# A change to a kernel

A Trainium2 kernel in raw Bass. Each change is traced through the code before it is run; then its result is given, and at the end why.

## The inputs

From the reference program:

~~~python
D_MODEL = 2048
BATCH = 1
SEQ = 256
DEPTH = 1
DEC_BATCH = 8
DEC_SEQ = 8
PAST_LEN = 2048
PAGE_SIZE = 128
LRU_WIDTH = D_MODEL // 2
LRU_BLOCKS = 16
LRU_BLOCK = LRU_WIDTH // LRU_BLOCKS
LRU_C = 8.0
CONV_WIDTH = 4
DN_HEAD_DIM = 128
DN_HEADS = (D_MODEL // 2) // DN_HEAD_DIM
DN_DK = DN_HEAD_DIM
DN_DV = DN_HEAD_DIM
DN_QK = DN_HEADS * DN_DK
DN_VW = DN_HEADS * DN_DV
DN_CHUNK = 64
POOL_WIDTH = D_MODEL // 2
POOL_WINDOWS = (2, 4, 8, 16)
POOL_GROUPS = 4
POOL_GROUP = POOL_WIDTH // POOL_GROUPS
POOL_BUF = 15
D_FF = 4 * D_MODEL
EPS = 1e-6
IN_SPLITS = (LRU_WIDTH, LRU_WIDTH, DN_QK, DN_QK, DN_VW, DN_VW, DN_HEADS, DN_HEADS, POOL_WIDTH, D_MODEL, D_MODEL, D_MODEL)
D_IN = sum(IN_SPLITS)
kernel_name = 'hybrid_rglru_deltanet_pool_step'
~~~

The reference program's inputs, by name, type and shape:

~~~text
x_prompt: float32 [1, 256, 2048]
x_sample: float32 [8, 8, 2048]
state_lru_h: float32 [1, 8, 1024]
state_lru_conv: float32 [1, 8, 3, 1024]
state_dn_s: float32 [1, 8, 8, 128, 128]
state_dn_conv: float32 [1, 8, 3, 3072]
state_pool: float32 [1, 8, 15, 1024]
norm_mix: float32 [1, 2048]
w_in: float32 [1, 2048, 13328]
lru_conv_w: float32 [1, 4, 1024]
lru_conv_b: float32 [1, 1024]
lru_gate_a_w: float32 [1, 16, 64, 64]
lru_gate_a_b: float32 [1, 1024]
lru_gate_x_w: float32 [1, 16, 64, 64]
lru_gate_x_b: float32 [1, 1024]
lru_lambda: float32 [1, 1024]
dn_conv_w: float32 [1, 4, 3072]
dn_a_log: float32 [1, 8]
dn_dt_bias: float32 [1, 8]
dn_norm_w: float32 [1, 128]
pool_w: float32 [1, 4, 256, 256]
pool_scale: float32 [1, 1024]
w_br_lru: float32 [1, 1024, 2048]
w_br_dn: float32 [1, 1024, 2048]
w_br_pool: float32 [1, 1024, 2048]
w_out: float32 [1, 2048, 2048]
norm_mlp: float32 [1, 2048]
w_up: float32 [1, 2048, 8192]
w_down: float32 [1, 8192, 2048]
norm_final: float32 [2048]
~~~

## The kernel

This version passes the check below. Parts that the changes do not touch are left out, as marked.

~~~python
from contextlib import ExitStack
import numpy as np
import concourse.bass as bass
from concourse import mybir
ALU = mybir.AluOpType
ACT = mybir.ActivationFunctionType
F32 = mybir.dt.float32
F32R = mybir.dt.float32r
P = 128
D = 2048
NP, DB, DT = 256, 8, 8
NS = DB * DT
N = NP + NS
# ... lines 14 to 19 left out
GROUPS, GW_ = 4, 256
EPS = 1e-6
XL0, GL0, Q0, BA0 = 0, W, 2 * W, 6 * W
Z0 = 5 * W
U0 = 6 * W + 2 * HEADS
# ... lines 25 to 30 stand in the diff
C_DNW = C_CB + 5 * KW
C_ALOG, C_DTB = C_DNW + 1, C_DNW + 2
NPAR = C_DNW + 3
RING, BANKS = 6, 4
TILE = 4 * 256
# ... lines 36 to 45 left out
class Chain:
    def __init__(self, eng, sem):
        self.eng, self.sem, self.n, self.loop = eng, sem, 0, None
    def link(self, ins):
        ins.then_inc(self.sem, 1)
        self.n += 1
        if self.loop is None:
            self.eng.wait_ge(self.sem, self.n)
        else:
            it, start, first, per = self.loop
            self.eng.wait_ge(self.sem, it * per + (self.n - first * per))
    def enter(self, it, first, per):
        assert self.loop is None
        self.loop = (it, self.n, first, per)
    def leave(self, times, name):
        _, start, _, per = self.loop
        assert self.n - start == per, (name, self.n - start)
        self.n, self.loop = start + times * per, None
def cols(t, index, width, lo=0, n=None, rows=P):
    n = width if n is None else n
    if isinstance(index, int):
        return t[0:rows, index * width + lo:index * width + lo + n]
    return t[0:rows, bass.ds(index * width + lo, n)]
def build(nc, A):
    with ExitStack() as ctx:
        place = [(nc.sbuf_base + 31) // 32 * 32]
        def sb(name, n, dt=F32):
            t = nc.alloc_sbuf_tensor_at(name, [P, n], dt, offset=place[0])
            place[0] += (4 * n + 31) // 32 * 32
            return t
        at_raw = place[0]
        RAW, HI = sb("raw", RING * TILE), sb("hi", RING * TILE, F32R)
        LO = nc.alloc_sbuf_tensor_at("lo", [P, RING * TILE], F32R, offset=at_raw)
        XH, XL = sb("x_hi", KD * N, F32R), sb("x_lo", KD * N, F32R)
        OH, OL = sb("o_hi", KW * N, F32R), sb("o_lo", KW * N, F32R)
        MG = sb("merged", KD * N)
        at_qkv = place[0]
        QKV = sb("qkv", 24 * N)
        SCR = sb("scratch", 24 * N)
        at_end = place[0]
        MH = nc.alloc_sbuf_tensor_at("merged_hi", [P, KD * N], F32R, offset=at_qkv + 4 * KD * N)
        ML = nc.alloc_sbuf_tensor_at("merged_lo", [P, KD * N], F32R, offset=at_qkv + 8 * KD * N)
        assert at_qkv + 12 * KD * N == at_end
        X2 = QKV[:, 0:KD * N]
        V0 = 16 * N
        PRM = sb("params", NPAR)
        R = sb("rms_scale", N)
        GS = sb("gate", 2 * N)
        RN, BG = sb("qk_scale_rows", N), sb("beta_gamma_rows", N)
# ... lines 95 to 102 stand in the diff
        SELW = sb("sample_tokens", P)
        BM = sb("batch_mask", DB)
        LH0, LHO = sb("lru_h0", KW * DB), sb("lru_h_out", KW * (DB + 1))
        NSP = sb("lru_rate", KW)
        RC = sb("pool_recip", GROUPS * 16)
        F16 = sb("pool_first", 32)
        SMALL = sb("small", 4)
# ... lines 110 to 112 left out
        def scr(lo, n, rows=P):
            return SCR[0:rows, lo:lo + n]
        CI, CO, PAD = scr(0, CT * 24), scr(768, CT * 27), [scr(1632, 347), scr(1984, 347)]
# ... lines 116 to 121 stand in the diff
        HR = nc.alloc_sbuf_tensor_at("head_rows", [P, 2 * N], F32R, offset=at_qkv + 4 * 24 * N)
        RM = [HR[:, 0:N], HR[:, N:2 * N]]
        WX = scr(2 * N, 4 * P, NS)
        VT, XX, YY = scr(2 * N, N), scr(3 * N, N), scr(4 * N, N)
        o = 5 * N + 64
        XT, KT, QT, KB, EG, WK1, QG1, WQS, DTM, LT, QKD = (
            scr(o, N), scr(o + N, N), scr(o + 2 * N, N), scr(o + 3 * N, N), scr(o + 4 * N, N),
            scr(o + 5 * N, P), scr(o + 5 * N + P, P), scr(o + 5 * N + 2 * P, 32 * DB), scr(o + 7 * N, N), scr(o + 8 * N, N), scr(o + 9 * N, N))
        o += 10 * N
# ... lines 131 to 136 stand in the diff
        DD = scr(2730, 2 * N)
        PW = scr(3370, GROUPS * 2 * GW_)
        PI, PO = scr(5418, KW * DB * PB), scr(6378, KW * (DB + 1) * PB)
        ZT, O1 = scr(0, 2 * N), scr(2 * N, 2 * N)
        RO = scr(4 * N, N, 16)
        ZR = nc.alloc_sbuf_tensor_at("z_rows", [P, 2 * N], F32R, offset=at_qkv + 4 * 29 * N)
        ZRM = [ZR[:, 0:N], ZR[:, N:2 * N]]
        OSQ = scr(7 * N, 8 * N)
        OV, OT = scr(7 * N, N, 16), scr(8 * N, N, 16)
        RT = [scr(15 * N, N), scr(16 * N, N)]
        HF = scr(0, 2 * N)
        T0, T1, T2 = RT[0], RT[1], scr(17 * N, N)
        SQB, TOK = QKV[:, 16 * N:18 * N], scr(18 * N, 5 * 4)
        tokens = ((P, 0), (P, P), (NS, 2 * P))
        MB = [ctx.enter_context(nc.psum_tensor(f"main{i}", [P, 512], F32)) for i in range(4)]
        AX = [ctx.enter_context(nc.psum_tensor(f"aux{i}", [P, 512], F32)) for i in range(4)]
# ... lines 153 to 169 left out
            "gw_loaded", "gates_psum", "gate_tanh", "log_a_ready", "a_ready", "one_minus_a2", "root_ready",
            "h_ready", "lho_copied", "gelu_sq", "gelu_in", "gelu_tanh"))
        of_ready, ohi_ready, o_ready = sem("of_ready"), sem("ohi_ready"), sem("o_ready")
# ... lines 173 to 182 stand in the diff
            "pool_loaded", "pool_prefix", "pool_tail", "pool_d", "pool_psum"))
        osq_ready, o_ss_psum, ro_ready, zm_ready, zb_psum, zr_tanh = map(sem, (
            "o_sq", "o_ss_psum", "o_scale_rows", "z_rows", "z_bcast", "z_tanh"))
# ... lines 186 to 195 left out
        def _(sp):
# ... lines 197 to 199 left out
            def load(n0, per, it, j, w, row, col):
# ... lines 201 to 204 left out
                rows = w[row:row + 512] if isinstance(row, int) else w[bass.ds(row, 512)]
                src = rows[:, col:col + 256] if isinstance(col, int) else rows[:, bass.ds(col, 256)]
# ... lines 207 to 252 left out
            for it in range(0, 4):
                gated(it, GPD_N, "dn")
# ... lines 255 to 269 left out
        def _(pool):
            ch = Chain(pool, pool_step)
            pool.memset(ones[:], 1.0).then_inc(ones_ready, 1)
            def select(t, pattern, base, mult, op=ALU.is_ge, fill=0.0):
                ch.link(pool.affine_select(out=t, in_=t, compare_op=op, fill=fill, base=base,
                                           pattern=pattern, channel_multiplier=mult))
            pool.memset(EONE[:], 0.0)
            pool.memset(PAD[0][:, 0:CW - 1], 0.0)
            pool.memset(PAD[1][:, 0:CW - 1], 0.0)
# ... lines 279 to 285 stand in the diff
            pool.memset(ID2[:], 0.0)
            pool.memset(SELW[:], 0.0)
            pool.memset(SEG, 1.0)
# ... lines 289 to 291 left out
            ch.link(pool.memset(F16[:], 0.0))
            pool.memset(EONE[:, 15:16], 1.0)
            ch.link(pool.memset(SELS[0:8, 0:P].bitcast(F32), 1.0))
            ch.link(pool.memset(SELS[32:40, 0:P].bitcast(F32), 1.0))
# ... lines 296 to 301 left out
            select(ident[:], [[-1, P]], 0, 1, ALU.not_equal, 1.0)
            select(SMALL[:, 1:2], [[0, 1]], -HEADS, 1)
            for c in range(2):
                select(MASKI[:, c * P:(c + 1) * P], [[1, P]], 0, -1)
            select(MASKI[:, NP:N], [[1, NS]], 0, -1)
            select(MASKI[:, NP:N], [[-DT, DB], [0, DT]], 0, 1)
            select(MASKI[:, NP:N], [[DT, DB], [0, DT]], DT - 1, -1)
            select(BM[:], [[-DT, DB]], 0, 1)
# ... lines 310 to 316 stand in the diff
                select(m, [[0, nb], [-1, 2 * s]], s - 1, 0)
            def add_squares(i):
                pool.wait_ge(sqx_ready, i + 1)
                ins = pool.tensor_tensor(QKV[:, 0:2 * N], QKV[:, 0:2 * N], QKV[:, 2 * i * N:2 * (i + 1) * N], ALU.add)
                if i == 5:
                    ins.then_inc(sqx_pool, 1)
                else:
                    ch.link(ins)
# ... lines 325 to 329 left out
            add_squares(3)
            level_mask(1)
            add_squares(4)
# ... lines 333 to 341 stand in the diff
            ch.link(pool.tensor_tensor(BM[0:NS, 0:4], BM[0:NS, 0:4], BM[0:NS, 4:8], ALU.add))
            for r in (0, 32):
                ins = pool.tensor_scalar(SELS[r:r + 16, P:2 * P], SELS[r:r + 16, 0:P].bitcast(F32), -1.0, 1.0,
                                         ALU.mult, ALU.add)
                ch.link(ins)
                ins = pool.tensor_tensor(ID2[r:r + 16, :], ident[r:r + 16, r:r + 8], ident[r:r + 16, r + 8:r + 16],
                                         ALU.add)
                if r == 0:
                    ch.link(ins)
# ... lines 351 to 353 left out
            def history(strip, strips_done, ct, evac):
                if strips_done is not None:
# ... lines 356 to 398 left out
            def head(h, following):
# ... lines 400 to 402 left out
                pool.tensor_tensor(DTM, DTM, MASKI[:], ALU.mult).then_inc(dtm_ready, 1)
                pool.wait_ge(khat_ready, h + 1)
                pool.wait_ge(vt_ready, h + 1)
                pool.tensor_tensor(QG1, QT[:, P:2 * P], EG[:, P:2 * P], ALU.mult)
                pool.tensor_tensor(samples_of(WQS, DT), samples_of(QT[:, NP:N], 0), samples_of(EG[:, NP:N], 0),
                                   ALU.mult).then_inc(qg_ready, 1)
                if following:
                    rows(h + 1).then_inc(rm_ready, 1)
                pool.wait_ge(dn_done, h + 1)
# ... lines 412 to 421 stand in the diff
            def clear_decay():
                ch.link(pool.memset(DTM, 0.0))
                pool.sem_inc(rm_ready, 1)
            def half(h0):
                ch.link(pool.memset(WQS, 0.0))
# ... lines 427 to 442 left out
            ch.link(pool.memset(ups[:, :, 0:PB], 0.0))
# ... lines 444 to 507 left out
        def qkv_steps(rms, silu, rows):
# ... lines 509 to 511 left out
            for i, part in enumerate((0, 1, 6, 2, 4, 5)):
# ... lines 513 to 517 left out
        def dn_place(k, peeled):
            if peeled:
                after = (0, 6, 11, 14, 17, 21, 24, 28, 30, 33, 35, 38, 40, 43, 45, 48, 51, 54, 59)[k]
                return 5 + after // 8, after % 8
            if k < 6:
                return ((1, 7), (2, 5), (3, 7), (4, 2), (4, 5), (4, 7))[k]
# ... lines 524 to 530 stand in the diff
            return steps
        @block.scalar
        def _(act):
            ch = Chain(act, act_step)
# ... lines 535 to 549 left out
            for g in range(4):
# ... lines 551 to 559 left out
                for i in (2 * g, 2 * g + 1):
                    act.activation(QKV[:, 2 * i * N:2 * (i + 1) * N], MG[:, 2 * i * N:2 * (i + 1) * N],
# ... lines 562 to 565 left out
            def row_scalars(part):
# ... lines 567 to 577 left out
                if part == 3:
                    act.wait_ge(row_cols, 1)
                    for c, n in enumerate((P, P, NS)):
# ... lines 581 to 589 left out
            def qk_squares(i):
# ... lines 591 to 593 left out
                for r in range(4 * i, 4 * i + 4):
                    if r >= 8:
                        act.wait_ge(sq_used, 1 + r - 7)
                    act.activation(SQ8[:, r % 8 * N:(r % 8 + 1) * N], QKV[:, r * N:(r + 1) * N],
# ... lines 598 to 648 left out
            def dn_step(h, k):
                if k == 0:
                    act.wait_ge(bc_psum, h + 1)
                    act.wait_ge(dt_ready, h + 1)
                    act.activation(DTM, DTM, ACT.Exp).then_inc(dt_exp, 1)
                    act.activation(EG, AX[2][:, 0:N], ACT.Exp)
                    act.activation(VT, cols(QKV, h, N, V0), ACT.Copy).then_inc(vt_ready, 1)
                elif k == 1:
# ... lines 657 to 666 left out
                    ins.then_inc(tok_scaled, 1)
                elif k == 15:
                    act.wait_ge(uw_psum, h + 1)
# ... lines 670 to 673 left out
                    act.activation(WK1, AX[1][:, P:2 * P], ACT.Copy, scale=-1.0).then_inc(w0_ready, 1)
                elif k == 16:
                    act.wait_ge(s1_psum, h + 1)
                    act.activation(S1, AX[2][:, 0:P], ACT.Copy).then_inc(s1_ready, 1)
            def gated(it, n0, t0, h0, after):
                if it == 0:
                    own = {8: [lambda: gate(0, 0, t0, 0)], 10: [lambda: dn_step(h0, 0)], 11: [lambda: dn_step(h0, 1)]}
                else:
                    own = joined({8: [lambda: gate(it, 0, t0, 0)]}, dn_steps(dn_step, it + h0, False))
# ... lines 683 to 699 left out
            def o_squares():
                act.wait_ge(dn_done, HEADS)
                act.activation(OSQ, QKV[:, V0:V0 + 8 * N], ACT.Square).then_inc(osq_ready, 1)
# ... lines 703 to 768 left out
        def _(dve):
            ch = Chain(dve, dve_step)
            link = ch.link
            dve.sem_inc(lo_ready, RING)
            dve.sem_inc(evacuated, BANKS)
            def tt(out, a, b, op):
                return dve.tensor_tensor(out, a, b, op)
# ... lines 776 to 780 left out
            def split(n0, per, it, j):
# ... lines 782 to 784 left out
                tt(LO[:, t], RAW[:, t], HI[:, t].bitcast(F32), ALU.subtract).then_inc(lo_ready, 1)
            def tile_done(n0, per, it, j):
                dve.wait_ge(tile_used, it * per + (n0 + j + 1 + RING))
            def rsqrt(n, ss, t0, t1, t2, out, inv_n, rows_scale=None, more=()):
# ... lines 789 to 791 left out
                dve.sem_inc(var_ready, 1)
# ... lines 793 to 806 left out
            for g in range(4):
                split(0, 8, 0, 2 * g)
                for k in range(4 * g, 4 * g + 4):
                    dve.wait_ge(xhi_ready, k + 1)
                    c = slice(k * N, (k + 1) * N)
                    stt(XL[:, c], MG[:, c], PRM[:, C_MIX + k:C_MIX + k + 1], XH[:, c].bitcast(F32),
                        ALU.mult, ALU.subtract).then_inc(xlo_ready, 1)
# ... lines 814 to 818 left out
            tt(QKV[:, 0:N], QKV[:, 0:N], QKV[:, N:2 * N], ALU.add).then_inc(sqx_sum, 1)
# ... lines 820 to 855 left out
            def silu(strip):
# ... lines 857 to 862 left out
                stt(cols(QKV, strip, 2 * N), TH, 1.0, CV, ALU.add, ALU.mult).then_inc(qkv_ready, 1)
# ... lines 864 to 867 left out
            def row_scalars(part):
# ... lines 869 to 877 left out
                elif part == 1:
# ... lines 879 to 881 left out
                    dve.sem_inc(row_c, 1)
# ... lines 883 to 888 left out
                elif part == 2:
# ... lines 890 to 899 left out
                    dve.sem_inc(row_e, 1)
# ... lines 901 to 905 left out
                elif part == 5:
# ... lines 907 to 915 left out
                    dve.sem_inc(row_g, 1)
                elif part == 3:
# ... lines 918 to 921 left out
                    dve.sem_inc(row_cols, 1)
# ... lines 923 to 927 left out
            def row_norms():
# ... lines 929 to 932 left out
                dve.sem_inc(row_beg, 1)
# ... lines 934 to 944 left out
            def lru_step(it, k):
# ... lines 946 to 955 left out
                elif k == 2:
                    dve.wait_ge(root_ready, it + 1)
                    link(stt(TI, TR, 0.5, TI, ALU.mult, ALU.mult))
                    for m in range(2):
                        first = slice(m * N + NP, (m + 1) * N, DT)
# ... lines 961 to 963 left out
                    for m in range(2):
                        first = slice(m * N + NP, (m + 1) * N, DT)
# ... lines 966 to 968 left out
                    for m in range(2):
                        c = slice(m * N, (m + 1) * N)
                        ins = dve.tensor_tensor_scan(TR[:, c], AA[:, c], TI[:, c], 0.0, ALU.mult, ALU.add)
                    ins.then_inc(h_ready, 1)
                elif k == 3:
# ... lines 974 to 976 left out
                elif k == 4:
# ... lines 978 to 980 left out
                elif k == 5:
                    dve.wait_ge(gth_ready, it + 1)
                    link(stt(GL, GQ[it], 1.0, GL, ALU.add, ALU.mult))
                elif k == 6:
                    dve.wait_ge(h_ready, it + 1)
                    stt(GL, TR, 0.5, GL, ALU.mult, ALU.mult).then_inc(of_ready, 1)
                else:
                    dve.wait_ge(ohi_ready, it + 1)
                    tt(cols(OL, it, 2 * N), GL, cols(OH, it, 2 * N).bitcast(F32), ALU.subtract).then_inc(o_ready, 1)
# ... lines 990 to 1005 left out
            def merge(n0, t0, g0, it, s, branch):
# ... lines 1007 to 1020 left out
                ins.then_inc(merged_ready, 1)
                dve.wait_ge(mhi_ready, it * 2 + (s + 1))
# ... lines 1023 to 1029 stand in the diff
                    for c, (n, lo, hi) in enumerate(((P, 0, P), (P, P, 2 * P), (NS, NP, N))):
                        ins = ts(DTM[0:n, lo:hi], AX[2][0:n, lo:hi], cols(COL, h, 1, c * 56 + 8, 1, n),
                                 ALU.subtract, 0.0, ALU.min)
                    ins.then_inc(dt_ready, 1)
                    link(tt(KT, cols(QKV, h, N, 8 * N), AX[0][:, 0:N], ALU.mult))
                    tt(QT, cols(QKV, h, N), AX[1][:, 0:N], ALU.mult)
                    tt(KB, KT, AX[3][:, 0:N], ALU.mult).then_inc(khat_ready, 1)
# ... lines 1037 to 1078 stand in the diff
                    dve.tensor_copy(WS, AX[2][:, 2 * P:3 * P]).then_inc(ws_ready, 1)
                elif k == 17:
                    dve.wait_ge(w1_psum, h + 1)
                    tt(U12[:, 0:P], U12[:, 0:P], AX[1][:, P:2 * P], ALU.add)
                    link(tt(U12[0:NS, P:2 * P], U12[0:NS, P:2 * P], AX[1][0:NS, 2 * P:3 * P], ALU.add))
                    tt(WX.rearrange("p (b v) -> p b v", b=4), U12[0:NS, None, P:2 * P].to_broadcast([NS, 4, P]),
                       BM[0:NS, 0:4, None].to_broadcast([NS, 4, P]), ALU.mult).then_inc(w_ready, 1)
                elif k == 18:
                    dve.wait_ge(fin_psum, h + 1)
                    dve.tensor_copy(cols(QKV, h, N, V0), AX[3][:, 0:N])
                    stt(S1, S1, EG[:, NP - 1:NP], AX[2][:, 0:P], ALU.mult, ALU.add)
                    for b in range(DB):
                        t = NP + DT * b + DT - 1
                        c = slice(b * P, (b + 1) * P)
                        ins = stt(SS[:, c], SS[:, c], EG[:, t:t + 1], AX[b // 4][:, b % 4 * P:(b % 4 + 1) * P],
                                  ALU.mult, ALU.add)
                    ins.then_inc(dn_done, 1)
            def gated(it, n0, t0, g0, h0, branch, after):
                gate0, merge0 = lambda: gate(n0, t0, it, 0), lambda: merge(n0, t0, g0, it, 0, branch)
# ... lines 1098 to 1104 stand in the diff
            def late(it, n0, t0, g0, h0, branch):
                gate1, merge1 = lambda: gate(n0, t0, it, 1), lambda: merge(n0, t0, g0, it, 1, branch)
                dn = [lambda k=k: dn_step(h0, k) for k in range(19)]
                if h0 is not None and it == 0:
                    return {1: [dn[7], dn[8]], 2: [dn[9], dn[10], dn[11]], 3: [dn[12], gate1, dn[13], dn[14]],
                            4: [dn[16]], 5: [dn[17], merge1, dn[18]]}
                if h0 is None:
# ... lines 1112 to 1120 left out
            def pool_sums(g):
# ... lines 1122 to 1138 left out
                link(tt(F16[:].rearrange("p (m c) -> p m c", m=2), src[:, :, PB:PB + 16],
                        RC[:, None, 16 * g:16 * (g + 1)].to_broadcast([P, 2, 16]), ALU.mult))
                for m in range(2):
                    tt(DD[:, m * N:m * N + 16], F16[:, 16 * m:16 * (m + 1)], ups[:, m, PB:PB + 16], ALU.subtract)
                    stt(DD[:, m * N + 16:m * N + NP], src[:, m, PB + 16:PB + NP], 1.0 / w,
                        ups[:, m, PB + 16:PB + NP], ALU.mult, ALU.subtract)
                    v3 = lambda t: t[:, m, PB + NP:455].rearrange("p (b t) -> p b t", b=DB)[:, :, PB:PB + DT]
                    ins = stt(DD[:, m * N + NP:(m + 1) * N].rearrange("p (b t) -> p b t", b=DB), v3(src), 1.0 / w,
                              v3(ups), ALU.mult, ALU.subtract)
                ins.then_inc(d_ready, 1)
            def pool_out(g):
# ... lines 1150 to 1155 left out
                c = slice(2 * g * N, 2 * (g + 1) * N)
                tt(OL[:, c], DD, OH[:, c].bitcast(F32), ALU.subtract).then_inc(o_ready, 1)
# ... lines 1158 to 1165 left out
            def o_norm():
# ... lines 1167 to 1170 left out
                dve.sem_inc(ro_ready, 1)
            def z_out(s):
# ... lines 1173 to 1185 left out
                tt(OL[:, c], O1, OH[:, c].bitcast(F32), ALU.subtract).then_inc(o_ready, 1)
# ... lines 1187 to 1221 left out
            def relu2(it, s):
# ... lines 1223 to 1228 left out
                tt(OL[:, c], HF, OH[:, c].bitcast(F32), ALU.subtract).then_inc(hm_ready, 1)
# ... lines 1230 to 1234 left out
            def mlp(it, after):
                own = {8 + 4 * s: [lambda s=s: relu2(it, s)] for s in range(4)}
# ... lines 1237 to 1255 left out
            dve.sem_inc(tok_var, 1)
# ... lines 1257 to 1273 left out
        def _(pe):
            pe.sem_inc(tile_used, RING)
# ... lines 1276 to 1279 left out
            def tile(n0, per, t0, tper, it, j, t, kb, blocks, xh, xl, wait=None, between=(), half=None):
                slot = (n0 + it * per + j) % RING
                pe.wait_ge(lo_ready, it * per + (n0 + j + 1 + RING))
                if wait is not None:
                    pe.wait_ge(*wait)
                for m in range(2):
                    if kb == 0:
                        pe.wait_ge(evacuated, it * tper + (t0 + t + m + 1))
                    for k in range(4):
                        at = slot * TILE + k * 256 + m * P
# ... lines 1290 to 1301 left out
            def first_tile(j):
                g, s = j // 2, j % 2
                pe.wait_ge(lo_ready, j + 1 + RING)
                for k in range(4 * g, 4 * g + 4):
                    pe.wait_ge(xlo_ready, k + 1)
                    x = slice(k * N, (k + 1) * N)
                    for m in range(2):
                        at = j % RING * TILE + k % 4 * 256 + m * P
                        ins = product(MB[2 * s + m][:, 0:N], HI[:, at:at + P], LO[:, at:at + P], XH[:, x], XL[:, x],
                                      k == 0, k == KD - 1)
                ins.then_inc(tile_used, 1)
            def x_sum():
                pe.wait_ge(sqx_sum, 1)
                pe.wait_ge(ones_ready, 1)
                pe.matmul(AX[0][:, 0:N], ones[:], QKV[:, 0:N], start=True, stop=True).then_inc(sq_used, 1)
            def beta_a(j):
                slot = (BA_N + j) % RING
                pe.wait_ge(lo_ready, BA_N + j + 1 + RING)
                for k in range(8 * j, 8 * j + 8):
                    x = slice(k * N, (k + 1) * N)
                    at = slot * TILE + k % 8 * P
                    ins = product(AX[3][:, 0:N], HI[:, at:at + P], LO[:, at:at + P], XH[:, x], XL[:, x],
# ... lines 1324 to 1334 left out
            def strip(n0, per, t0, tper, it, j, t, xh, xl, waits=None, tiles=4, between=None):
                for i in range(tiles):
                    tile(n0, per, t0, tper, it, j + i, t, 4 * i, 4 * tiles, xh, xl,
                         None if waits is None else waits(i), (between or {}).get(j + i, ()))
            def turn_rows():
                pe.wait_ge(row_g, 1)
                for c, (n, lo, hi) in enumerate(((P, 0, P), (P, P, 2 * P), (NS, NP, N))):
                    for i, row in enumerate((ROW[9], ROW[2], ROW[8])):
                        ins = pe.transpose(AX[0][0:n, c * 48 + i * 16:c * 48 + (i + 1) * 16], row[:, lo:hi],
                                           ident[0:16, 0:16])
# ... lines 1345 to 1371 left out
                ins.then_inc(gates_psum, 1)
            def lru(it, between):
                strip(LRU_N, 8, LRU_T, 4, it, 0, 0, XH, XL, between=between)
# ... lines 1375 to 1381 stand in the diff
                if k == 0:
                    pe.wait_ge(rm_ready, h + 1)
# ... lines 1384 to 1387 left out
                    lo, hi = SELS[:, 0:P], SELS[:, P:2 * P]
                    mm(AX[2][:, 0:N], hi, RM[1])
                    mm(AX[0][:, 0:N], hi, RM[0])
                    mm(AX[1][:, 0:N], lo, RM[0])
                    mm(AX[3][:, 0:N], lo, RM[1]).then_inc(bc_psum, 1)
# ... lines 1393 to 1432 stand in the diff
                    pe.wait_ge(w0_ready, h + 1)
                    pe.wait_ge(qg_ready, h + 1)
                    pe.wait_ge(ss_loaded, h * 16 + 16)
                    mm(AX[3][:, 0:P], W0, QKD[:, 0:P])
# ... lines 1437 to 1441 left out
                    mm(AX[2][:, 0:P], KDC[:, 0:P], W0).then_inc(s1_psum, 1)
                elif k == 17:
                    pe.wait_ge(s1_ready, h + 1)
                    pe.wait_ge(ws_ready, h + 1)
                    mm(AX[1][:, P:2 * P], WK1, S1)
                    mm(AX[1][:, 2 * P:3 * P], SELW[:], WS).then_inc(w1_psum, 1)
                elif k == 18:
                    pe.wait_ge(w_ready, h + 1)
                    pe.matmul(AX[3][:, P:2 * P], S1, QG1, start=True, stop=False)
                    pe.matmul(AX[3][:, P:2 * P], U12[:, 0:P], QKD[:, P:2 * P], start=False, stop=True)
                    pe.matmul(AX[3][:, NP:N], U12[:, P:2 * P], QKD[:, NP:N], start=True, stop=False)
                    pe.matmul(AX[3][:, NP:N], WS, ident.rearrange("p (b x) -> p b x", b=DB)[:, :, DT:2 * DT],
                              start=False, stop=True)
                    mm(AX[2][:, 0:P], KDC[:, P:2 * P], U12[:, 0:P])
                    for i in range(2):
                        ins = mm(AX[i][:, 0:512], KDC[32 * i:32 * (i + 1), 2 * P:3 * P], WX[32 * i:32 * (i + 1), :])
                    ins.then_inc(fin_psum, 1)
            def gated(it, n0, t0, h0, first, o0, between=None):
# ... lines 1460 to 1466 stand in the diff
                                between[j] = list(between.get(j, ())) + [(b, lambda h=h, k=k: dn_step(h, k, first))]
                for s in range(2):
                    strip(n0, 12, t0, 8, it, 6 * s, 4 * s, XH, XL, between=between)
                    strip(n0, 12, t0, 8, it, 6 * s + 4, 4 * s + 2, OH, OL,
                          waits=(lambda i: (o_ready, o0 + 2 * (i + 1))) if first is not None and s == 0 else None,
# ... lines 1472 to 1475 left out
            def pool_product(g):
# ... lines 1477 to 1482 left out
                for m in range(2):
                    for k in range(2):
                        at = (2 * g + k) * GW_ + m * P
                        ins = pe.matmul(AX[m][:, 0:N], PW[:, at:at + P], DD[:, k * N:(k + 1) * N],
# ... lines 1487 to 1601 left out
~~~

## The check

Each version is built for the chip and then run in the instruction-level simulator with its race detector on. The run must end, and the outputs must be finite and agree with the reference within bounds. A version can fail by a data race, a semaphore race, a deadlock, NaN or inf, wrong values, a read of memory that it has not written, or a refusal by the build. The simulator fills memory that was never written with NaN and refuses most reads of bytes that still belong to an earlier tile. The race detector takes semaphore waits and drains, with what follows from them, as order. Queue order serves between TensorE's matmuls and transposes, except in the row-tile case below; on another engine it does not order a compute instruction's write after an earlier compute instruction's read, whatever the distance. It also counts as data races, when nothing orders them, two engines on one PSUM bank and 32-partition quadrant, reads included; two matmuls from different row tiles of one tiling mode into one bank and quadrant; and two Pool instructions in which different Q7 cores both read or both write the same 16 partitions, the cores being counted from each operand's start partition. A wait on an engine's compute instruction covers its earlier compute instructions. Most reads of SBUF or PSUM bytes last written under another tensor's name are refused, padding included.

## Change 1, to the kernel above

~~~diff
--- before.py
+++ after.py
@@ -25,6 +25,7 @@
 G0 = {"lru": U0 + W, "dn": U0 + W + D, "pool": U0 + W + 2 * D}
 BACK = {"lru": D, "dn": D + W, "pool": D + 2 * W}
 CT = 32
+CB, SMALL_LEVELS = 32, 4
 C_MIX, C_MLP, C_FIN, C_CW = 0, KD, 2 * KD, 3 * KD
 C_CB = C_CW + CT * CW
 C_GA, C_GX, C_LAM, C_PS = C_CB + KW, C_CB + 2 * KW, C_CB + 3 * KW, C_CB + 4 * KW
@@ -95,8 +96,8 @@
         RS, SELS = sb("rows_split", 2 * N, F32R), sb("row_pickers", 2 * P, F32R)
         COL = sb("token_columns", 3 * 56)
         MASKI = sb("mask_incl", N)
-        LM = sb("level_masks", 6 * P)
-        M1T = sb("mask_first_t", P)
+        LM = sb("level_masks", 2 * P)
+        CM = sb("block_masks", 6 * CB)
         ident, ones = sb("ident", P), sb("ones", P)
         EONE = sb("one_column", 32)
         ID2 = sb("ident_pairs", 8)
@@ -116,6 +117,7 @@
         CV, TR, TI, TH, G2, GL, AA = (scr(2336 + 2 * N * i, 2 * N) for i in range(7))
         GWT = scr(2336 + 14 * N, 4 * P)
         SEG = scr(2336 + 14 * N + 4 * P, N, 16)
+        FM = QKV[:, 18 * N:18 * N + 6 * P]
         ROW = [SCR[0:16, 2976 + N * i:2976 + N * (i + 1)] for i in (0, 1, 2, 3, 6, 7, 8, 9, 10, 11)]
         SQ8, SQA = MG[:, 0:8 * N], MG[:, 0:2 * N]
         GQ = (G2, G2, G2, MG[:, 14 * N:16 * N])
@@ -131,6 +133,8 @@
         VB, KBG, KDC = scr(o, 3 * P), scr(o + 3 * P, 3 * P), scr(o + 6 * P, 3 * P)
         W0, U12, S1, WS = scr(o + 9 * P, P), scr(o + 10 * P, 2 * P), scr(o + 12 * P, P), scr(o + 13 * P, P)
         SS = scr(o + 14 * P, DB * P)
+        QKS = scr(2 * N + 3 * N + 64 + 2 * N, 2 * N).rearrange("p (g n) -> p g n", g=2)[:, :, NP:N]
+        XTC, XXC, YYC = W0[:, 0:3 * CB], U12[:, 0:3 * CB], YY[:, 0:3 * CB]
         assert o + 22 * P == 24 * N
         UP = scr(0, 910)
         SA, SB_ = scr(910, 910), scr(1820, 910)
@@ -173,10 +177,10 @@
         gate_ready, merged_ready, mhi_ready, mlo_ready = map(sem, (
             "gate_ready", "merged_ready", "merged_hi_ready", "merged_lo_ready"))
         (rm_ready, bc_psum, dt_ready, dt_exp, dtm_ready, qg_ready, khat_ready, vt_ready, tok_psum, tok_scaled,
-         lt_ready, xt_psum, x_ready, y_psum, y_ready, z_psum, uw_psum, w0_ready, s1_psum, s1_ready, ws_ready,
+         x_cleared, x_ready, y_psum, y_ready, z_psum, uw_psum, w0_ready, s1_psum, s1_ready, ws_ready,
          w1_psum, w_ready, fin_psum, dn_done, ss_loaded, ss_stored) = map(sem, (
             "dn_rows", "dn_bcast_psum", "dn_decay_in", "dn_decay_exp", "dn_decay_masked", "dn_qg", "dn_khat",
-            "dn_v_copied", "dn_tok_psum", "dn_tok_scaled", "dn_lt", "dn_xt_psum", "dn_x", "dn_y_psum", "dn_y",
+            "dn_v_copied", "dn_tok_psum", "dn_tok_scaled", "dn_x_cleared", "dn_x", "dn_y_psum", "dn_y",
             "dn_z_psum", "dn_uw_psum", "dn_w0", "dn_s1_psum", "dn_s1", "dn_ws", "dn_w1_psum", "dn_w", "dn_fin_psum",
             "dn_done", "dn_state_loaded", "dn_state_stored"))
         pool_loaded, pfx_ready, ptail_copied, d_ready, py_psum = map(sem, (
@@ -279,7 +283,7 @@
             pool.memset(ident[:], 0.0)
             pool.memset(MASKI[:], 1.0)
             pool.memset(LM[:], 1.0)
-            pool.memset(M1T[:], 1.0)
+            pool.memset(FM[:, 0:5 * P], 1.0)
             pool.memset(BM[:], 1.0)
             pool.memset(RS[:].bitcast(F32), 0.0)
             pool.memset(SELS[:].bitcast(F32), 0.0)
@@ -310,7 +314,8 @@
             select(BM[:], [[DT, DB]], DT - 1, -1)
             def level_mask(level):
                 s = 2 << level
-                m = LM[:, level * P:(level + 1) * P]
+                m = FM[:, (level + 1) * P:(level + 2) * P] if level < SMALL_LEVELS else \
+                    LM[:, (level - SMALL_LEVELS) * P:(level - SMALL_LEVELS + 1) * P]
                 nb = P // (2 * s)
                 select(m, [[-2 * s, nb], [0, 2 * s]], -s, 1)
                 select(m, [[2 * s, nb], [0, 2 * s]], 2 * s - 1, -1)
@@ -333,9 +338,13 @@
             add_squares(5)
             for level in range(2, 6):
                 level_mask(level)
-            select(M1T[:], [[-2, P // 2], [0, 2]], 0, 1)
-            select(M1T[:], [[2, P // 2], [0, 2]], 0, -1)
-            select(M1T[:], [[0, P // 2], [1, 2]], -1, 0)
+            select(FM[:, 0:P], [[-2, P // 2], [0, 2]], 0, 1)
+            select(FM[:, 0:P], [[2, P // 2], [0, 2]], 0, -1)
+            select(FM[:, 0:P], [[0, P // 2], [1, 2]], -1, 0)
+            ch.link(pool.tensor_copy(FM[:, 5 * P:6 * P], ident[:]))
+            fm = FM.rearrange("p (m j c) -> p m j c", m=6, j=4)
+            ch.link(pool.tensor_tensor(fm[:, :, 0:2, :], fm[:, :, 0:2, :], fm[:, :, 2:4, :], ALU.add))
+            ch.link(pool.tensor_tensor(CM.rearrange("p (m c) -> p m c", m=6), fm[:, :, 0, :], fm[:, :, 1, :], ALU.add))
             ch.link(pool.tensor_scalar(SMALL[:, 2:3], SMALL[:, 1:2], -1.0, 1.0, ALU.mult, ALU.add))
             ch.link(pool.tensor_copy(SELW[:, 0:NS].rearrange("p (b t) -> p b t", b=DB),
                                      ident.rearrange("p (b x) -> p b x", b=DB)[:, :, 0:DT]))
@@ -412,10 +421,15 @@
                 pool.dma_start(A["s_out"][:, h].rearrange("b k v -> k b v"),
                                SS.rearrange("p (b v) -> p b v", b=DB)).then_inc(ss_stored, 16)
                 pool.dma_start(A["p_out"][h], S1).then_inc(ss_stored, 16)
+                if following:
+                    pool.memset(XT[:, 0:NP], 0.0)
+                    pool.memset(XX[:, 0:NP], 0.0).then_inc(x_cleared, 1)
                 pool.wait_ge(ss_stored, h * 32 + 32)
             def clear_rows():
-                for t in (XT, LT, XX, YY, QKD):
-                    pool.memset(t[NS:P, NP:N], 0.0)
+                pool.memset(XT, 0.0)
+                ch.link(pool.memset(XX[:, 0:NP], 0.0))
+                pool.sem_inc(x_cleared, 1)
+                pool.memset(QKD[NS:P, NP:N], 0.0)
                 for t in (VB, KBG):
                     pool.memset(t[NS:P, 2 * P:3 * P], 0.0)
                 ch.link(pool.memset(U12[NS:P, P:2 * P], 0.0))
@@ -524,7 +538,7 @@
             return (5 + (k - 6) // 2, (3, 7)[k % 2]) if k < 18 else (11, 6)
         def dn_steps(step, h, late):
             steps = {}
-            for k in range(19):
+            for k in (0, 1, *range(3, 19)):
                 pos = dn_place(k, False)[0] + 4
                 if (pos > 12) == late:
                     steps.setdefault(pos - 12 * late, []).append(lambda k=k: step(h, k))
@@ -1023,7 +1037,22 @@
                 stt(cols(ML, it, 4 * N, 2 * s * N, 2 * N), sums, 0.5,
                     cols(MH, it, 4 * N, 2 * s * N, 2 * N).bitcast(F32), ALU.mult, ALU.subtract) \
                     .then_inc(mlo_ready, 1)
-            both = ((P, slice(0, NP), True), (NS, slice(NP, N), False))
+            both = ((P, slice(0, NP)), (NS, slice(NP, N)))
+            def beside(t, i, j):
+                return t[CB * i:CB * (i + 1), 0:NP].rearrange("p (u x) -> p u x", u=2)[:, :, CB * j:CB * (j + 1)]
+            def diagonal(t, i, units=None):
+                if units == 2 or i >= 2:
+                    return beside(t, i, i)
+                wide = t[CB * i:CB * (i + 1), CB * i:CB * i + 2 * P]
+                tail = t[CB * i:CB * (i + 1), CB * i:CB * i + 2 * P + CB]
+                return bass.AP(tail.tensor, tail.offset, [list(tail.ap[0]), [P, 3], [1, CB]])
+            def blocks(t, i):
+                n = 3 if i < 2 else 2
+                return t[CB * i:CB * (i + 1), 0:n * CB].rearrange("p (u c) -> p u c", u=n)
+            def mask(m, i=None):
+                if i is None:
+                    return CM[:, None, m * CB:(m + 1) * CB].to_broadcast([P, 2, CB])
+                return CM[CB * i:CB * (i + 1), None, m * CB:(m + 1) * CB].to_broadcast([CB, 3 if i < 2 else 2, CB])
             def dn_step(h, k):
                 if k == 0:
                     dve.wait_ge(bc_psum, h + 1)
@@ -1037,42 +1066,65 @@
                 elif k == 1:
                     dve.wait_ge(tok_psum, h + 1)
                     dve.wait_ge(dtm_ready, h + 1)
-                    for n, c, _ in both:
-                        ins = tt(LT[0:n, c], AX[0][0:n, c], DTM[0:n, c], ALU.mult)
+                    tt(LT[:, 0:NP], AX[0][:, 0:NP], DTM[:, 0:NP], ALU.mult)
+                    link(tt(LT[0:NS, NP:N], AX[1][0:NS, N:N + NS], DTM[0:NS, NP:N], ALU.mult))
+                    for i in range(4):
+                        ins = tt(blocks(YYC, i), diagonal(LT, i), mask(0, i), ALU.mult)
                     link(ins)
-                    m = M1T[:, None, :].to_broadcast([P, 2, P])
-                    tt(YY[:, 0:NP].rearrange("p (c i) -> p c i", c=2), LT[:, 0:NP].rearrange("p (c i) -> p c i", c=2),
-                       m, ALU.mult)
-                    link(tt(YY[0:NS, NP:N], LT[0:NS, NP:N], M1T[0:NS, 0:NS], ALU.mult))
-                    idb = ident[:, None, :].to_broadcast([P, 2, P])
-                    tt(XT[:, 0:NP].rearrange("p (c i) -> p c i", c=2), idb,
-                       YY[:, 0:NP].rearrange("p (c i) -> p c i", c=2), ALU.subtract)
-                    tt(XT[0:NS, NP:N], ident[0:NS, 0:NS], YY[0:NS, NP:N], ALU.subtract).then_inc(lt_ready, 1)
-                    for n, c, _ in both:
+                    tt(XTC[:, 0:2 * CB].rearrange("p (u c) -> p u c", u=2), mask(5),
+                       YYC[:, 0:2 * CB].rearrange("p (u c) -> p u c", u=2), ALU.subtract)
+                    link(tt(XTC[0:NS, 2 * CB:3 * CB], CM[0:NS, 5 * CB:6 * CB], YYC[0:NS, 2 * CB:3 * CB], ALU.subtract))
+                    dve.transpose(XXC[:, 0:2 * CB], XTC[:, 0:2 * CB])
+                    dve.transpose(XXC[0:NS, 2 * CB:3 * CB], XTC[0:NS, 2 * CB:3 * CB]).then_inc(x_ready, 1)
+                    for n, c in both:
                         tt(QKD[0:n, c], AX[1][0:n, c], DTM[0:n, c], ALU.mult)
-                elif k == 2:
-                    dve.wait_ge(xt_psum, h + 1)
-                    dve.tensor_copy(XX[:, 0:NP], AX[0][:, 0:NP])
-                    dve.tensor_copy(XX[0:NS, NP:N], AX[0][0:NS, NP:N]).then_inc(x_ready, 1)
                 elif k < 15 and k % 2:
                     level = (k - 3) // 2
                     dve.wait_ge(y_psum, h * 6 + (level + 1))
-                    m = LM[:, level * P:(level + 1) * P]
-                    ins = tt(YY[:, 0:NP].rearrange("p (c i) -> p c i", c=2),
-                             AX[1][:, 0:NP].rearrange("p (c i) -> p c i", c=2),
-                             m[:, None, :].to_broadcast([P, 2, P]), ALU.mult)
-                    if level < 2:
-                        ins = tt(YY[0:NS, NP:N], AX[1][0:NS, NP:N], m[0:NS, 0:NS], ALU.mult)
+                    if level < SMALL_LEVELS:
+                        ins = tt(YYC[:, 0:2 * CB].rearrange("p (u c) -> p u c", u=2),
+                                 AX[0][:, 0:2 * CB].rearrange("p (u c) -> p u c", u=2), mask(level + 1), ALU.mult)
+                        if level < 2:
+                            ins = tt(YYC[0:NS, 2 * CB:3 * CB], AX[0][0:NS, 2 * CB:3 * CB],
+                                     CM[0:NS, (level + 1) * CB:(level + 2) * CB], ALU.mult)
+                    else:
+                        m = LM[:, (level - SMALL_LEVELS) * P:(level - SMALL_LEVELS + 1) * P]
+                        ins = tt(YY[:, 0:NP].rearrange("p (c i) -> p c i", c=2),
+                                 AX[1][:, 0:NP].rearrange("p (c i) -> p c i", c=2),
+                                 m[:, None, :].to_broadcast([P, 2, P]), ALU.mult)
                     ins.then_inc(y_ready, 1)
                 elif k < 15:
                     level = (k - 4) // 2
                     dve.wait_ge(z_psum, h * 6 + (level + 1))
-                    for n, c, prompt in both:
-                        if prompt or level < 2:
-                            if level < 5:
-                                tt(XX[0:n, c], XX[0:n, c], AX[2][0:n, c], ALU.subtract)
-                            ins = tt(XT[0:n, c], XT[0:n, c], AX[3][0:n, c], ALU.subtract)
-                    ins.then_inc(x_ready, 1)
+                    if level < SMALL_LEVELS - 1:
+                        ins = tt(XTC[:, 0:2 * CB], XTC[:, 0:2 * CB], AX[0][:, P:P + 2 * CB], ALU.subtract)
+                        c = slice(2 * CB, 3 * CB)
+                        if level == 0:
+                            ins = tt(XTC[0:NS, c], XTC[0:NS, c], AX[0][0:NS, P + 2 * CB:P + 3 * CB], ALU.subtract)
+                        if level == 1:
+                            for i in range(2):
+                                r = slice(CB * i, CB * (i + 1))
+                                ins = tt(XT[r, NP + CB * i:NP + CB * (i + 1)], XTC[r, c], AX[0][r, P + 2 * CB:P + 3 * CB],
+                                         ALU.subtract)
+                        link(ins)
+                        ins = dve.transpose(XXC[:, 0:2 * CB], XTC[:, 0:2 * CB])
+                        if level == 0:
+                            ins = dve.transpose(XXC[0:NS, c], XTC[0:NS, c])
+                        ins.then_inc(x_ready, 1)
+                    elif level == SMALL_LEVELS - 1:
+                        for i in range(4):
+                            r = slice(CB * i, CB * (i + 1))
+                            ins = tt(diagonal(XT, i, 2), XTC[r, 0:2 * CB].rearrange("p (u c) -> p u c", u=2),
+                                     AX[0][r, P:P + 2 * CB].rearrange("p (u c) -> p u c", u=2), ALU.subtract)
+                        link(ins)
+                        for i in range(4):
+                            ins = dve.transpose(diagonal(XX, i, 2), diagonal(XT, i, 2))
+                        ins.then_inc(x_ready, 1)
+                    else:
+                        if level < 5:
+                            tt(XX[:, 0:NP], XX[:, 0:NP], AX[2][:, 0:NP], ALU.subtract)
+                        ins = tt(XT[:, 0:NP], XT[:, 0:NP], AX[3][:, 0:NP], ALU.subtract)
+                        ins.then_inc(x_ready, 1)
                 elif k == 16:
                     dve.wait_ge(s1_psum, h + 1)
                     dve.wait_ge(s1_ready, h + 1)
@@ -1098,7 +1150,7 @@
                 dn = [lambda k=k: dn_step(h0, k) for k in range(19)]
                 own = {8: [gate0], 10: [merge0]}
                 if h0 is not None and it == 0:
-                    own = {8: [gate0], 9: [dn[0]], 10: [dn[1], dn[2]], 11: [dn[3], merge0, dn[4]], 12: [dn[5], dn[6]]}
+                    own = {8: [gate0], 9: [dn[0]], 10: [dn[1]], 11: [dn[3], merge0, dn[4]], 12: [dn[5], dn[6]]}
                 elif h0 is not None:
                     own = joined(own, dn_steps(dn_step, it + h0, False))
                 walk(split, n0, 12, it, 12, joined(after, own))
@@ -1375,7 +1427,12 @@
                 strip(LRU_N, 8, LRU_T, 4, it, 4, 2, XH, XL, between=between)
             for it in range(4):
                 lru(it, {7: [(7, lambda: gates(it))]})
-            units = ((P, 0, P), (P, P, 2 * P), (NS, NP, N))
+            wide_x, wide_k, wide_v = (scr(lo, 3 * P) for lo in (5 * N + 64, 6 * N + 64, 2 * N))
+            def tiles32(level):
+                for u in range(3 if level < 2 else 2):
+                    for i in range(4 if u < 2 else 2):
+                        yield (u, i, slice(CB * i, CB * (i + 1)), slice(CB * u, CB * (u + 1)),
+                               slice(u * P + CB * i, u * P + CB * (i + 1)))
             def dn_step(h, k, first):
                 def mm(out, a, b):
                     return pe.matmul(out, a, b, start=True, stop=True)
@@ -1393,40 +1450,44 @@
                 elif k == 1:
                     pe.wait_ge(khat_ready, h + 1)
                     pe.wait_ge(vt_ready, h + 1)
-                    for n, lo, hi in units:
-                        mm(AX[0][0:n, lo:hi], KT[:, lo:hi], KB[:, lo:hi])
-                        mm(AX[1][0:n, lo:hi], KT[:, lo:hi], QT[:, lo:hi])
-                    for c, (n, lo, hi) in enumerate(units):
-                        pe.transpose(AX[2][0:n, c * P:(c + 1) * P], VT[:, lo:hi], ident[:])
-                        ins = pe.transpose(AX[3][0:n, c * P:(c + 1) * P], KT[:, lo:hi], ident[:])
+                    pe.wait_ge(x_cleared, h + 1)
+                    for lo in (0, P):
+                        mm(AX[0][:, lo:lo + P], KT[:, lo:lo + P], KB[:, lo:lo + P])
+                        mm(AX[1][:, lo:lo + P], KT[:, lo:lo + P], QT[:, lo:lo + P])
+                    mm(AX[1][:, NP:NP + P].rearrange("p (g n) -> p g n", g=2), wide_k[:, NP:NP + P], QKS)
+                    for c in range(3):
+                        pe.transpose(AX[2][:, c * P:(c + 1) * P], wide_v[:, c * P:(c + 1) * P], ident[:])
+                        ins = pe.transpose(AX[3][:, c * P:(c + 1) * P], wide_k[:, c * P:(c + 1) * P], ident[:])
                     ins.then_inc(tok_psum, 1)
-                elif k == 2:
-                    pe.wait_ge(lt_ready, h + 1)
-                    for n, lo, hi in units[0:2]:
-                        pe.transpose(AX[0][:, lo:hi], XT[:, lo:hi], ident[:])
-                    mm(AX[0][0:NS, NP:N], XT[:, NP:N], ident[:, 0:NS]).then_inc(xt_psum, 1)
                 elif k < 15 and k % 2:
                     level = (k - 3) // 2
                     pe.wait_ge(x_ready, h * 7 + (level + 1))
-                    for n, lo, hi in units[:3 if level < 2 else 2]:
-                        ins = mm(AX[1][0:n, lo:hi], LT[:, lo:hi], XX[:, lo:hi])
+                    if level < SMALL_LEVELS:
+                        for u, i, r, c, at in tiles32(level):
+                            ins = mm(AX[0][r, c], LT[r, at], XXC[r, c])
+                    else:
+                        if level == SMALL_LEVELS:
+                            pe.wait_ge(tok_scaled, h + 1)
+                        for lo in (0, P):
+                            ins = mm(AX[1][:, lo:lo + P], LT[:, lo:lo + P], XX[:, lo:lo + P])
                     ins.then_inc(y_psum, 1)
                 elif k < 15:
                     level = (k - 4) // 2
                     pe.wait_ge(y_ready, h * 6 + (level + 1))
-                    if level == 0:
-                        pe.wait_ge(tok_scaled, h + 1)
-                    for n, lo, hi in units[:3 if level < 2 else 2]:
-                        if level < 5:
-                            mm(AX[2][0:n, lo:hi], XT[:, lo:hi], YY[:, lo:hi])
-                        ins = mm(AX[3][0:n, lo:hi], YY[:, lo:hi], XT[:, lo:hi])
+                    if level < SMALL_LEVELS:
+                        for u, i, r, c, at in tiles32(level):
+                            ins = mm(AX[0][r, P + CB * u:P + CB * (u + 1)], YYC[r, c], XTC[r, c])
+                    else:
+                        for lo in (0, P):
+                            if level < 5:
+                                mm(AX[2][:, lo:lo + P], XT[:, lo:lo + P], YY[:, lo:lo + P])
+                            ins = mm(AX[3][:, lo:lo + P], YY[:, lo:lo + P], XT[:, lo:lo + P])
                     ins.then_inc(z_psum, 1)
                 elif k == 15:
                     pe.wait_ge(x_ready, h * 7 + 7)
-                    for c, (n, lo, hi) in enumerate(units):
-                        mm(AX[0][0:n, c * P:(c + 1) * P], XT[:, lo:hi], VB[:, c * P:(c + 1) * P])
-                    for c in (1, 2):
-                        n, lo, hi = units[c]
+                    for c in range(3):
+                        mm(AX[0][:, c * P:(c + 1) * P], wide_x[:, c * P:(c + 1) * P], VB[:, c * P:(c + 1) * P])
+                    for c, lo, hi in ((1, P, 2 * P), (2, NP, N)):
                         ins = mm(AX[1][:, lo:hi], KBG[:, c * P:(c + 1) * P], XT[:, lo:hi])
                     ins.then_inc(uw_psum, 1)
                 elif k == 16:
@@ -1460,7 +1521,7 @@
                 between = dict(between or {})
                 if h0 is not None:
                     for h in (h0, it + h0) if it == 1 else (it + h0,):
-                        for k in range(19):
+                        for k in (0, 1, *range(3, 19)):
                             j, b = dn_place(k, h == h0)
                             j -= 12 * (it + h0 - h)
                             if 0 <= j < 12:
~~~

### Trace

1. Hunks in order.
 - CB=32 and SMALL_LEVELS=4.
 - LM shrinks to 2P, M1T goes, CM takes 6·32 columns.
 - FM is a view of QKV at 18N.
 - QKS views QT and KB; XTC, XXC, YYC view W0, U12, YY.
 - Semaphores lt_ready and xt_psum go, x_cleared comes.
 - Pool builds masks in FM and folds them into CM, and clears XT and XX per head.
 - k=2 leaves the step lists.
 - DVE gains block helpers, 32×32 transposes and new k=1, y and z steps.
 - PE gains wide operands and 32×32 tile matmuls in AX[0].

2. Space. Removed: 4P+P = 640 floats. Added: 192. SBUF use falls.

3. Masks. FM spans 5760..6528 of QKV's 7680 columns. `pool.memset(FM[:, 0:5 * P], 1.0)` fills five masks and the sixth copies ident. Level 0 has s=2 (block 4) in slot 1; level 3 has s=16 (block 32) in slot 4; levels 4 and 5 use LM slots 0 and 1. Each small mask is block diagonal within 32 columns, so adding the four j blocks leaves for row p exactly block p//32. The two folds are linked. The squares reach only 16N and SQB 18N, so neither touches FM. Can a QKV strip write reach FM early? The strip schedule's waits are left out, though `history(...)` on Pool follows the mask code. DVE reads CM after `dve.wait_ge(dtm_ready, h + 1)`, a later Pool instruction, which covers the fold.

4. Clears. XT is 1664..1984 and XX 960..1280; XX overlaps WX (640..1152, rows 0:64). Could Pool clear XX while PE still reads WX? Pool first does `pool.wait_ge(dn_done, h + 1)`, and DVE raises that after `fin_psum`, so k=18 and the k=15 reads of XT are finished. In each half of four heads x_cleared gets 1 from clear_rows, then one more for each following head of that half: 8 at the last head, matching PE's `x_cleared, h + 1`. DVE's diagonal writes come after tok_psum, which PE raises after x_cleared. Columns NP:N of XT are cleared once in each half of four heads, and afterwards in that half only the two diagonal blocks are rewritten, so the rest stay zero.

5. Could head 0's clear hit live convolution data or deadlock? The old clear already wrote XX and YY columns inside CO (768..1632) and XT columns inside PAD[0]. It also wrote KBG, inside the LRU scratch. The enlarged clear adds rows and columns of those same buffers; the exact call site is left out. The old PE read of cleared XT rows was covered only through DVE's wait on dtm_ready, which puts clear_rows ahead of that increment. dtm_ready needs only k=0 work, so no cycle with PE k=1 appears.

6. Wide operands.
 - wide_k at 6N+64 is KT plus QT[0:64], both written before khat_ready.
 - wide_v at 2N is VT plus XX[0:64], the latter zeroed under x_cleared.
 - wide_x is XT plus KT[0:64], finite.
 - All are in scratch under one name.
 - QKS picks QT[256:320] and KB[256:320]. Stationary rows 0:64 are sample keys, so AX[1][0:64,256:320] is K·Q and 320:384 is K·KB. DVE reads `AX[1][0:NS, N:N + NS]` for LT, the second. Columns end at 384 of 512.
 - At k=15 the extra output rows are finite; the readers on ACT are left out, but rows 64: are not token rows and U12's are kept zero by Pool.

7. DVE k=1. The second LT product is linked and covers the first. For i=0 `diagonal` names columns 0,128,256; for i=1 it names 32,160,288, ending at 319, inside LT. For i=2,3 only two blocks are used, so LT rows 64: beyond NP are never read. Output YYC block u is u·32. Inputs share a quadrant. The last YYC write is linked, then XTC = I−YYC is linked, then the block transposes give XXC, whose last one raises x_ready. Each 32×32 block is transposed independently, as the Trainium skill's Vector engine page states, which is what XXC needs. QKD comes after, reading AX[1]; PE's next AX[1] write is level 4, after later x_ready counts.

8. Counts. x_ready is one at k=1 and one per level 0..5, seven in all; PE waits 7h+1 .. 7h+6 and k=15 waits 7h+7. y_psum and z_psum are six each, so the constants agree. k=2 is gone from the PE list, from `dn_steps` and from DVE's it==0 list. A few late-list lines are left out; the visible late list starts at dn[7].

9. Tile matmuls. Level 0: u=0,i=0 writes AX[0][0:32,0:32] from rows 0:32; u=1,i=3 writes AX[0][96:128,32:64] from rows 96:128; u=2,i=1 writes AX[0][32:64,64:96]. Do two row tiles meet one bank and quadrant? Row tile i always goes to output quadrant i, so no. Start partitions are 0/32/64/96, legal on the TensorE page. Each group is one start=True matmul, so clearing the quadrant's bits loses no partial sum. Then z writes columns 128..223 only after y_ready, after DVE has read 0..95.

10. DVE hazards at levels. Level 0 rewrites XTC after z_psum. PE's z read and the earlier transpose's read are both finished: x_ready → y_psum → y_ready → z_psum. XXC is rewritten after PE's y read. Level 1 sends sample blocks to XT[0:64, NP..], completing block size 8 for DT=8. Level 2 handles two units. Level 3 writes XT diagonals `t[32i.., u·128+32i]`, links, and transposes them into XX. Off-diagonal bytes are the zeros of step 4.

11. Is the level 3 transpose legal on a [32,2,32] strided pattern? Each unit is one 32×32 block with contiguous columns and the output has the same shape. The Trainium skill gives 32×32 block transposes and four-dimensional operands; it does not name a bar on this stride. It stays the least certain operand.

12. Levels 4 and 5. AX[2] and AX[3] still hold token transposes for ACT until tok_scaled; PE waits `tok_scaled` at the level 4 y step, before its first write there. LM slots 0 and 1 have the right masks. XX and XT updates match the full-width form. Algebra: XX is XTᵀ, Y = mask(LTᵀ·XX), XT −= Yᵀ·XT, the same at small and large blocks.

13. Reuse of W0 and U12. ACT writes W0 after uw_psum, which follows x_ready 7h+7, so every XTC and XXC access is over. For head h+1, DVE rewrites them after its own waits on s1_psum and fin_psum, which cover PE's last reads. YYC's next write likewise follows.

14. No fault was found. The riskiest new access is the clear of XX over WX, closed by `pool.wait_ge(dn_done, h + 1)` and `pe.wait_ge(x_cleared, h + 1)`. What remains is the strided DVE transpose at the build, and FM against the hidden strip schedule. The version is expected to pass.

Verdict before the run: it passes the check (chance of passing: 82 in 100).

### Result

The version passed the check.

## Why change 1 passed

A near version failed with a data race:

~~~text
PsumBankConflict: PSUM bank conflict (core 0): PE WRITE(aux0) and the earlier DVE READ(aux0) both use PSUM bank 4, partitions 0-31, and nothing orders them: the earlier instruction is DVE instruction #619 and engine PE is only synchronized with DVE instructions through #618.
Prior Instruction I-5070 : DVE TensorTensor out=[dt.float32@scratch_58_set+1920:[[7680, 32], [1, 32]]] in=[dt.float32@scratch_58_set+6080:[[7680, 32], [1, 32]], dt.float32@aux0_set+192:[[512, 32], [1, 32]]] op=AluOpType.subtract 
[cut]
~~~

From that version to this one:

~~~diff
--- before.py
+++ after.py
@@ -1102,4 +1102,9 @@
                         if level == 0:
                             ins = tt(XTC[0:NS, c], XTC[0:NS, c], AX[0][0:NS, P + 2 * CB:P + 3 * CB], ALU.subtract)
+                        if level == 1:
+                            for i in range(2):
+                                r = slice(CB * i, CB * (i + 1))
+                                ins = tt(XT[r, NP + CB * i:NP + CB * (i + 1)], XTC[r, c], AX[0][r, P + 2 * CB:P + 3 * CB],
+                                         ALU.subtract)
                         link(ins)
                         ins = dve.transpose(XXC[:, 0:2 * CB], XTC[:, 0:2 * CB])
@@ -1107,9 +1112,4 @@
                             ins = dve.transpose(XXC[0:NS, c], XTC[0:NS, c])
                         ins.then_inc(x_ready, 1)
-                        if level == 1:
-                            for i in range(2):
-                                r = slice(CB * i, CB * (i + 1))
-                                tt(XT[r, NP + CB * i:NP + CB * (i + 1)], XTC[r, c], AX[0][r, P + 2 * CB:P + 3 * CB],
-                                   ALU.subtract)
                     elif level == SMALL_LEVELS - 1:
                         for i in range(4):
~~~

The easiest place to break is level 1, where `AX[0]` holds both products. DVE reads the sample z block from `AX[0][r, P + 2 * CB:P + 3 * CB]`. PE's next write to that bank is the level 2 product `mm(AX[0][r, c], LT[r, at], XXC[r, c])`, held only by `pe.wait_ge(x_ready, h * 7 + (level + 1))`.

In this version the two XT subtractions stand before `link(ins)` and the transpose that raises `x_ready`, so the wait covers both reads.

The near version had them after `ins.then_inc(x_ready, 1)`. Its message fits i = 0: scratch+1920 is XT's column 256 (1664 + 256), aux0+192 is P + 2·CB, and scratch+6080 is XTC's column 64 (6016 + 64). That read is DVE #619, and PE is ordered only through #618, which is likely the transpose that raised `x_ready`. The PE write is likely the level 2 product, as the message does not print its columns.

The deciding rule is in the check's text and on the Trainium skill's PSUM page: two engines on one bank and 32-partition quadrant must be ordered, even at different columns. Columns 0:64 against 192:224 therefore give no safety.

On a chip. No chip run of this version is shown, and a pass in the simulator leaves that open.

The trace in hindsight. Steps 8, 9 and 10 carried the forecast: the seven `x_ready` increments per head, the quadrant of each row tile, and the chain from `x_ready` to `z_psum`. Step 10 follows the reuse of XTC and XXC, but for level 1 says only that it "sends sample blocks to XT". It never sets those reads of `AX[0]` against PE's level 2 write, the one place the near version broke. Step 14 names the XX clear as riskiest instead.

The pass settles, for the check, the strided transpose doubted in step 11 and the FM timing left open in step 3. Steps 3, 5, 6, 8 and 13 leaned partly on left-out lines.

To carry over. When small products share one PSUM bank, check that every read of that bank by the other engine comes before the increment that releases the next matmul into it, whatever columns each one uses.
